# A change to a kernel

A Trainium2 kernel in raw Bass. Each change is traced through the code before it is run; then its result is given, and at the end why.

## The inputs

From the reference program:

~~~python
D_MODEL = 1024
BATCH = 1
SEQ = 512
DEPTH = 1
GRID_W = 64
CTX_LEN = 256
RET_HEADS = 8
RET_QK_DIM = 64
RET_V_DIM = 128
RET_QK_WIDTH = RET_HEADS * RET_QK_DIM
RET_V_WIDTH = RET_HEADS * RET_V_DIM
CHUNK = 128
ROPE_BASE = 10000.0
FOURIER_GROUPS = 4
FOURIER_GROUP_DIM = 128
FOURIER_WIDTH = FOURIER_GROUPS * FOURIER_GROUP_DIM
Q_OFF = 0
K_OFF = Q_OFF + RET_QK_WIDTH
V_OFF = K_OFF + RET_QK_WIDTH
G_OFF = V_OFF + RET_V_WIDTH
F_OFF = G_OFF + RET_V_WIDTH
IN_COLS = F_OFF + FOURIER_WIDTH
N_BRANCHES = 2
FFN_DIM = 2816
CONV_W = 3
N_MOD = 6
EPS = 1e-6
A_GROUPS = 8
A_WIDTH = 1024
A_GROUP_DIM = A_WIDTH // A_GROUPS
N_HEADS = 16
N_KV_HEADS = 4
HEAD_DIM = 64
B_WIDTH = N_HEADS * HEAD_DIM
KV_WIDTH = N_KV_HEADS * HEAD_DIM
WINDOW = 128
BLOCK = 128
N_EXPERTS = 16
CAPACITY_FACTOR = 2
D_EXPERT = 2048
OFF_U = 0
OFF_VA = OFF_U + A_WIDTH
OFF_Q = OFF_VA + A_WIDTH
OFF_K = OFF_Q + B_WIDTH
OFF_VB = OFF_K + KV_WIDTH
OFF_GATE = OFF_VB + KV_WIDTH
_drawn_inputs = setup_inputs
def setup_inputs(seed=0):
    out = dict(first_inputs(seed))
    for name, value in second_inputs(seed + 1).items():
        if name != "x":
            out[name + "_2"] = value
    return out
def setup_inputs(seed=0):
    import zlib
    import numpy as np
    out = dict(_drawn_inputs(seed))
    spreads = {}
    factors = {'b_mod': 4.787,
     'norm1_w': 4.223,
     'b_branch_gate': 8.0,
     'norm2_w': 3.28,
     'conv_b': 8.0,
     'ctx_2': 8.0,
     'c_ctx_2': 6.144,
     'b_ada_2': 5.752,
     'norm1_g_2': 8.0,
     'b_merge_gate_2': 8.0,
     'gmlp_ln_g_2': 8.0,
     'gmlp_ln_b_2': 8.0,
     'b_spatial_2': 8.0,
     'attn_sink_2': 8.0,
     'w_proj_b_2': 3.289,
     'norm2_g_2': 8.0}
    for name, (base, spread) in spreads.items():
        noise = np.random.default_rng([zlib.crc32(name.encode()), seed]).standard_normal(out[name].shape)
        drawn = base * np.exp(spread * noise) if base else spread * noise
        out[name] = __import__('jax').numpy.asarray(drawn.astype(out[name].dtype))
    for name, factor in factors.items():
        out[name] = (out[name] * factor).astype(out[name].dtype)
    return out
~~~

## The kernel

This version passes the check below. Parts that the changes do not touch are left out, as marked.

~~~python
from contextlib import ExitStack
import numpy as np
import concourse.bass as bass
from concourse import mybir
F32 = mybir.dt.float32
F32R = mybir.dt.float32r
ALU = mybir.AluOpType
ACT = mybir.ActivationFunctionType
AX = mybir.AxisListType
P = 128
D = 1024
KT = D // P
L = 512
TT = L // P
LC = 256
CT = LC // P
SLOTS = 6
RAW = 3
HIGH = 3
SLOT = 4096
EPS = 1e-6
H1, DK, DV = 8, 64, 128
FFN = 2816
FT = FFN // P
# ... lines 25 to 31 stand in the diff
PAIRS = NE // 2
FQ = DE // 512
STEPS = 4
PAIR_CHUNKS = 6 * STEPS
# ... lines 36 to 39 left out
CONST = {}
_n = 0
for _name, _w in (("ident", 128), ("swap1", 128), ("swap2", 128), ("mask", 256), ("iota", 64),
                  ("age", 4), ("modsel", 2), ("routesel", NE)):
    CONST[_name] = (_n, _n + _w)
# ... lines 45 to 50 stand in the diff
    def add(self, name, by, width=1):
        if width == 2 and len(self.units) % 2:
            self.units.append(None)
        i = len(self.tiles)
        assert name not in self.where, name
        nth = sum(1 for t in self.tiles if t[1] == by) + 1
        self.tiles.append((name, by, len(self.units), nth, width))
        self.where[name] = i
        self.units += [i] * width
    def bank(self, name):
        return self.tiles[self.where[name]][2] % 8
    def before(self, name):
        _, _, u, _, w = self.tiles[self.where[name]]
        need = {}
        for v in range(u, u + w):
            for back in range(v - 8, -1, -8):
                if self.units[back] is not None:
                    _, by, _, nth, _ = self.tiles[self.units[back]]
# ... lines 69 to 71 left out
def plan_banks():
# ... lines 73 to 171 left out
    rope("q2", 8)
# ... lines 173 to 177 left out
    for t in range(TT):
        b.add(("vb", t), "A")
    for i in range(2):
# ... lines 181 to 194 stand in the diff
    norm("n4")
    b.add("routeT", "A")
    b.add("router", "D")
# ... lines 198 to 209 left out
def build_two_blocks(nc, x, c, ctx, c_ctx, w_mod, b_mod, norm1_w, w_in, ret_decay_f, ret_decay_b,
# ... lines 211 to 218 left out
    with es:
        def sb(name, *shape):
            return es.enter_context(nc.sbuf_tensor(name, [P, *shape], F32))
# ... lines 222 to 225 left out
        slots, slots_r = zip(*(two_types(f"weights{i}", SLOT) for i in range(SLOTS)))
# ... lines 227 to 235 left out
        small = sb("small", 160)
        ps = es.enter_context(nc.psum_tensor("ps", [P, 8 * 512], F32))
        def const(name):
            a, b = CONST[name]
            return cst[:, a:b]
        ident = const("ident")
        eps_col = small[:, 0:1]
        def at(off, *dims, rounded=False):
            n = int(np.prod(dims))
            assert off + n <= AW, (off, n)
            v = (arena_r if rounded else arena)[:, off:off + n]
            if len(dims) == 2:
                v = v.rearrange("p (a b) -> p a b", a=dims[0])
            if len(dims) == 3:
                v = v.rearrange("p (a b c) -> p a b c", a=dims[0], b=dims[1])
            if len(dims) == 4:
                v = v.rearrange("p (a b c d) -> p a b c d", a=dims[0], b=dims[1], c=dims[2])
            return v
        def slot(i, k):
            return slots[i % SLOTS][:, :].rearrange("p (k n) -> p k n", k=k)
        names = """landed0 landed1 landed2 landed3 landed4 landed5 chunk_free tile_full freed_a freed_d consts_in
            vecs_in bcast_in dve_chain pool_chain ones_ready silu_ready mods_ready high_ready low_ready
# ... lines 258 to 265 stand in the diff
        FREED = {"A": S["freed_a"], "D": S["freed_d"]}
        def tile(name):
            w = banks.tiles[banks.where[name]][4]
            k = banks.bank(name)
            return ps[:, k * 512:k * 512 + 512 * w]
        filled = []
        def claim(pe, name):
            for by, count in banks.before(name):
                pe.wait_ge(FREED[by], count)
            return tile(name)
        def fill(name, last):
            assert banks.where[name] == len(filled), name
            filled.append(name)
            last.then_inc(S["tile_full"], 1)
        def wait_full(eng, name):
            eng.wait_ge(S["tile_full"], banks.where[name] + 1)
            return tile(name)
        evacuated = {"A": 0, "D": 0}
        def free(name, by, last):
            _, b, _, nth, _ = banks.tiles[banks.where[name]]
            evacuated[by] += 1
            assert b == by and nth == evacuated[by], name
            if last is None:
                nc.vector.sem_inc(FREED[by], 1)
            else:
                last.then_inc(FREED[by], 1)
        def wait_freed(eng, name):
            _, by, _, nth, _ = banks.tiles[banks.where[name]]
            eng.wait_ge(FREED[by], nth)
# ... lines 295 to 356 left out
        gate_split = split.index(chunk_at["m2", "gate", "a", 0])
        def high_slot(i):
            return HIGH + i % 2
        def next_splits(issued, name):
            n = chunk_at[name]
            ahead = [i for i, m in enumerate(split) if m > n][:1]
            upto = ahead[0] + 1 if ahead and split[ahead[0]] <= n + 2 else len([m for m in split if m <= n])
# ... lines 364 to 453 left out
        q2 = at(4096, KT, L)
        kdup = at(8192, NKV, L)
        krot = at(10240, 2, L)
        rope_cs2 = at(11264, 2, L)
        raw2 = at(12288, 2, L)
# ... lines 459 to 470 stand in the diff
        xe = at(12288, KT, P)
        y_sb = at(13312, D)
        rt_work = at(15360, L)
# ... lines 474 to 476 left out
        aff = at(17408, TT, NE)
# ... lines 478 to 484 left out
        decay = small[:, 8:24]
        sink = small[:, 24:40]
        ea = small[:, 64:80]
# ... lines 488 to 498 stand in the diff
            sp.dma_start(cst[:, :], consts).then_inc(S["consts_in"], 16)
            rows = [
                (0, V1["c"], c), (0, V1["c_ctx"], c_ctx), (0, V1["norm1"], norm1_w), (0, V1["norm2"], norm2_w),
# ... lines 502 to 512 left out
            for k, v in enumerate((ret_decay_f[0], ret_decay_b[0])):
                sp.dma_start(small[:, 8 + 8 * k:16 + 8 * k], v.partition_broadcast(P)).then_inc(S["bcast_in"], 16)
            sp.dma_start(small[:, 24:40], attn_sink_2[0].partition_broadcast(P)).then_inc(S["bcast_in"], 16)
# ... lines 516 to 531 left out
            def load(it, m):
# ... lines 533 to 538 left out
                sp.dma_start(slots[m % SLOTS][:, :], src).then_inc(S[f"landed{m % SLOTS}"], 16)
# ... lines 540 to 556 left out
        def _(pe):
# ... lines 558 to 811 left out
            for cc in range(TT):
                pe.wait_ge(S["ln_ready"], cc + 1)
                for g in range(NG):
                    t = claim(pe, ("mix", g)) if cc == 0 else tile(("mix", g))
                    last = pe.matmul(t[:, cc * P:(cc + 1) * P], va[:, cc, g * P:(g + 1) * P], ws_t[:, g, :],
                                     start=True, stop=True)
                    if cc == TT - 1:
                        fill(("mix", g), last)
            roped("q2", ("in2", 4), 0, 4, "swap2", raw2)
            roped("q2", ("in2", 5), 4, 4, "swap2", raw2, first=lambda: swap("q2", 3, "swap2", raw2))
            swap("q2", 7, "swap2", raw2)
            roped("k2", ("in2", 6), 0, 2, "swap2", raw2)
            swap("k2", 1, "swap2", raw2)
            token_tiles(("in2", 6), [("vb", t) for t in range(TT)], h_parts, c0=256, width=256)
# ... lines 826 to 877 stand in the diff
            pe.wait_ge(S["router_in"], 16)
            r = claim(pe, "routeT")
            for k in range(KT):
# ... lines 881 to 884 left out
            fill("routeT", last)
            r = claim(pe, "router")
# ... lines 887 to 894 left out
            pe.wait_ge(S["aff_ready"], 1)
# ... lines 896 to 899 left out
            pe.wait_ge(S["rank_ready"], 1)
# ... lines 901 to 904 left out
            pe.wait_ge(S["wsel_ready"], TT - 2)
# ... lines 906 to 925 left out
            def widen(it, j, first, full):
                wa, wb = expert_chunk(it, first + 2 * j, 2), expert_chunk(it, first + 2 * j + 1, 2)
                b0 = 0 if first == 0 else 4
# ... lines 929 to 992 left out
        def _(act_e):
# ... lines 994 to 1009 left out
            def norm_affine(m, dst, width, a, shift, high=None, nth=None):
                for k in range(KT + 1):
                    if k < KT:
                        act_e.wait_ge(S["scaled"], KT * m + k + 1)
                        A(dst[:, k, 0:width], dst[:, k, 0:width], ACT.Identity, bias=shift(k), scale=a(k)).then_inc(
# ... lines 1015 to 1017 left out
            def round_h(nth, k, high, src):
                act_e.wait_ge(S["h_plain"], KT * nth + k + 1)
                A(high(k, 0, src.shape[2]), src[:, k, :], ACT.Copy).then_inc(S["h_rounded"], 1)
            issued = [0]
            def prepare(name):
                for i in next_splits(issued, name):
# ... lines 1024 to 1027 left out
                    A(slots_r[high_slot(i)][:, 0:n], slots[sl][:, 0:n], ACT.Copy).then_inc(S["high_ready"], 1)
# ... lines 1029 to 1042 left out
            def branch_highs(tag, p):
                for k in range(branches[tag][p][1]):
                    A((h_high, h_low)[p][:, k, :], branch_views[tag][p][:, k, :], ACT.Copy).then_inc(
                        S["branch_high"], 1)
            def merge_gates(tag, vi):
                for i, (kind, part, nq) in enumerate(MERGE):
                    prepare((tag, kind, part, nq))
                    if kind == "gate":
                        first = 8 if (tag == "m1") == (part == "a") else 0
                        for n in range(4):
                            col = V1["b_gate"] + first + 4 * nq + n
                            copy_out((tag, "gate", part, nq, n), merge_views[tag]["ab".index(part)][:, 4 * nq + n, :],
                                     ACT.Sigmoid, bias=cols[:, vi, col:col + 1])
                    if i == 3:
                        if tag == "m1":
                            wait_freed(act_e, ("z", FG - 1))
                        else:
                            act_e.wait_ge(S["ya_ready"], NG)
                        branch_highs(tag, 0)
                    if i == 4:
# ... lines 1063 to 1069 stand in the diff
                        for k in range(KT):
                            act_e.wait_ge(S["merged_ready"], (0 if tag == "m1" else KT) + k + 1)
                            A(h_high[:, k, :], merge_views[tag][0][:, k, :], ACT.Copy).then_inc(S["merged_high"], 1)
                    if tag == "m1":
# ... lines 1074 to 1095 left out
            A(ea, decay, ACT.Exp).then_inc(S["decay_exp"], 1)
            act_e.wait_ge(S["decay_ready"], 1)
            for d in range(2):
                for t in range(CT):
                    c0 = CONST["age"][0] + 2 * d + t
                    A(ctxw[:, d, t, :], lg[:, 8 * d:8 * d + 8], ACT.Exp, scale=cst[:, c0:c0 + 1]).then_inc(
# ... lines 1102 to 1112 left out
            def decayed_queries(j):
# ... lines 1114 to 1116 left out
                A(qdec[:, 0, :], tpos, ACT.Exp, scale=qcol[:, 0, j:j + 1]).then_inc(S["table_in"], 1)
                A(qdec[:, 1, :], tpos, ACT.Exp, scale=qcol[:, 1, j:j + 1],
                  bias=qcol[:, 2, j:j + 1]).then_inc(S["table_in"], 1)
            def decay_table(h):
                if h >= 2:
                    wait_freed(act_e, ("s", h - 2, TT - 1))
                tb, c0, c1 = table[:, h % 2, :], (TT - 1) * P, TT * P
# ... lines 1124 to 1126 left out
                A(tb[:, c0:c1], tb[:, c0:c1], ACT.Exp).then_inc(S["table_exp"], 1)
# ... lines 1128 to 1170 left out
            def round_act(k):
                act_e.wait_ge(S["act_ready"], k + 1 if k < FT - 2 else FT)
                A(act_high(k), act[:, k, :], ACT.Copy).then_inc(S["act_high"], 1)
            for j in range(UPN):
                prepare(("up", j))
                for n in range(4):
                    f = 2 * j + n % 2 + (FT if n >= 2 else 0)
                    t = wait_full(act_e, ("up", j, n))
                    if j:
                        act_e.wait_ge(S["act_ready"], 2 * (j - 1) + 1 + n % 2)
                    A(conv[:, n, :], t, ACT.Identity, bias=cols[:, 2, 44 + f:45 + f],
                      scale=cols[:, 1, 44 + f:45 + f]).then_inc(S["conv_mid"], 1)
                for n in range(2):
                    wait_freed(act_e, ("up", j, n))
                    A(gelu_a[:, n, :], conv[:, n, :], ACT.Gelu_apprx_tanh).then_inc(S["gelu_ready"], 1)
# ... lines 1186 to 1211 left out
            for hh in range(2):
                prepare(("in2", 2 + hh))
                for t in range(TT):
                    copy_out(("va", hh, t), va[:, t, hh * 512:(hh + 1) * 512], ACT.Gelu_apprx_tanh)
                    if hh:
                        act_e.wait_ge(S["ln_stats"], t + 1)
                        A(stats[:, t, 14:15], stats[:, t, 13:14], ACT.Sqrt, bias=eps_col).then_inc(S["ln_root"], 1)
            for i in range(2):
                copy_out(("ws", i), ws_t[:, 4 * i:4 * i + 4, :].rearrange("p a b -> p (a b)"))
            for i in range(8):
                if i % 4 == 0:
                    prepare(("in2", 4 + i // 4))
                rope_raw("q2", i, 8 + i, raw2, HD ** -0.5)
# ... lines 1225 to 1229 left out
            act_e.wait_ge(S["q_ready"], 18)
            for t in range(TT):
                copy_out(("vb", t), vb[:, t, :], width=256)
# ... lines 1233 to 1261 stand in the diff
                    wait_spent(act_e, split[gate_split - 2])
                    wait_full(act_e, ("vc2", CT - 1))
                c = slice(q * SLOT // 4, (q + 1) * SLOT // 4)
                last = A(slots_r[high_slot(gate_split)][:, c], slots[split[gate_split] % RAW][:, c], ACT.Copy)
# ... lines 1266 to 1287 stand in the diff
                copy_out(("wt", q), wsel_t[:, q, :])
            def keep_gathered(it):
                for hh in range(2):
                    act_e.wait_ge(S["xe_full"], 2 * it + hh + 1)
                    A(xe[:, 4 * hh:4 * hh + 4, :].rearrange("p a b -> p (a b)"),
                      ps[:, (6 + hh) * 512:(7 + hh) * 512], ACT.Copy).then_inc(S["xe_ready"], 1)
            keep_gathered(0)
            for it in range(PAIRS):
                free_before = LOOP_FREE + it * PAIR_CHUNKS
                for n in range(FQ):
# ... lines 1298 to 1301 left out
                    A(hmid[:, n * 512:(n + 1) * 512], ps[:, n * 512:(n + 1) * 512], ACT.Silu).then_inc(
                        S["silu_done"], 1)
                for n in range(FQ):
                    act_e.wait_ge(S["hmt_full"], FQ * it + n + 1)
                    A(hmid_t[:, 4 * n:4 * n + 4, :].rearrange("p a b -> p (a b)"),
                      ps[:, n * 512:(n + 1) * 512], ACT.Copy).then_inc(S["hmt_ready"], 1)
# ... lines 1308 to 1310 left out
                for hh in range(2):
                    A(y_sb[:, hh * 512:(hh + 1) * 512], ps[:, (4 + hh) * 512:(5 + hh) * 512],
                      ACT.Copy).then_inc(S["y_ready"], 1)
# ... lines 1314 to 1318 left out
        def _(ve):
            chained = [0]
            def link(ins):
                chained[0] += 1
                ins.then_inc(S["dve_chain"], 1)
                ve.wait_ge(S["dve_chain"], chained[0])
# ... lines 1325 to 1327 left out
            def prepare(name):
                for i in next_splits(issued, name):
                    sl, n = split[i] % RAW, split_words(i)
                    ve.wait_ge(S["high_ready"], i + 1)
                    ve.tensor_tensor(slots_r[sl][:, 0:n], slots[sl][:, 0:n],
                                     slots_r[high_slot(i)][:, 0:n].bitcast(F32), ALU.subtract).then_inc(
# ... lines 1334 to 1387 left out
                free(name, "D", ve.tensor_tensor(dst.rearrange("p (h e) -> p h e", e=DV), t,
                                                 wide(negmean[:, 4:8].unsqueeze(2), P, 4, DV), ALU.add))
# ... lines 1390 to 1413 left out
                        free(name, "D", ve.tensor_tensor(v, t, v, ALU.mult))
# ... lines 1415 to 1427 left out
                    free(name, "D", ve.scalar_tensor_tensor(xT[:, n, :], t, cc[:, gate + n, 0:1], xT[:, n, :],
                                                            ALU.mult, ALU.add))
# ... lines 1430 to 1487 left out
            free("S", "D", ve.tensor_copy(state[:, :, :, :].rearrange("p d j e -> p (d j e)"), t))
# ... lines 1489 to 1520 left out
            for j in range(UPN):
                prepare(("up", j))
                for n in range(4):
                    f = 2 * j + n % 2 + (FT if n >= 2 else 0)
                    ve.wait_ge(S["conv_mid"], 4 * j + n + 1)
# ... lines 1526 to 1532 left out
                for n in range(2):
                    ve.wait_ge(S["gelu_ready"], 2 * j + n + 1)
                    ve.tensor_tensor(act[:, 2 * j + n, :], gelu_a[:, n, :], conv[:, 2 + n, :],
                                     ALU.mult).then_inc(S["act_ready"], 1)
# ... lines 1537 to 1560 left out
            for t in range(TT):
# ... lines 1562 to 1565 left out
                ve.bn_aggr(stats[:, t, 12:14], stats[:, t, 0:12]).then_inc(S["ln_stats"], 1)
                ve.wait_ge(S["ln_stats"], t + 1)
# ... lines 1568 to 1570 left out
                ve.wait_ge(S["ln_root"], t + 1)
                link(ve.reciprocal(stats[:, t, 14:15], stats[:, t, 14:15]))
                ve.scalar_tensor_tensor(va[:, t, :], va[:, t, :], stats[:, t, 14:15], ln_rows[:, 1, :],
                                        ALU.mult, ALU.add).then_inc(S["ln_ready"], 1)
            for g in range(NG):
                t = wait_full(ve, ("mix", g)).rearrange("p (c q) -> p c q", q=P)
                if g >= 2:
                    ve.wait_ge(S["ya_ready"], g - 1)
# ... lines 1579 to 1581 left out
            ve.wait_ge(S["ya_ready"], NG)
            for i in range(8):
                if i % 4 == 0:
                    prepare(("in2", 4 + i // 4))
                rope_sum("q2", i, 8 + i, rope_cs2, rsin2, rcos2, q2[:, i, :])
# ... lines 1587 to 1589 left out
                rope_sum("k2", i, 16 + i, rope_cs2, rsin2, rcos2, krot[:, i, :])
            ve.wait_ge(S["q_ready"], 18)
            for kv in range(NKV):
                for o in (0, 64):
# ... lines 1594 to 1599 stand in the diff
                    for o in (0, 64):
# ... lines 1601 to 1637 stand in the diff
                c = slice(q * SLOT // 4, (q + 1) * SLOT // 4)
                last = ve.tensor_tensor(slots_r[sl][:, c], slots[sl][:, c],
                                        slots_r[high_slot(gate_split)][:, c].bitcast(F32), ALU.subtract)
# ... lines 1641 to 1656 stand in the diff
            r = wait_full(ve, "router")[:, 0:TT * NE].rearrange("p (t e) -> p t e", e=NE)
            top = rt_small[:, 0:TT]
# ... lines 1659 to 1668 stand in the diff
                S["aff_ready"], 1)
            free("affT", "D", ve.tensor_copy(aff_t[0:NE, :], wait_full(ve, "affT")[0:NE, :]))
            wait_freed(ve, "affT")
            src = aff_t[0:NE, :]
            for i in range(CAP // 8):
                link(ve.max(top8[0:NE, :], src))
                link(ve.match_replace(out=rt_work[0:NE, :], in_to_replace=top8[0:NE, :], in_values=src,
                                      imm_value=-1.0))
                src = rt_work[0:NE, :]
            link(ve.tensor_tensor(chosen[0:NE, :], rt_work[0:NE, :], aff_t[0:NE, :], ALU.not_equal))
            link(ve.tensor_tensor_scan(rank[0:NE, :], chosen[0:NE, :], chosen[0:NE, :], 0.0, ALU.add, ALU.bypass))
            link(ve.tensor_tensor(rank[0:NE, :], rank[0:NE, :], chosen[0:NE, :], ALU.mult))
            ve.tensor_scalar(rank[0:NE, :], rank[0:NE, :], -1.0, None, ALU.add).then_inc(S["rank_ready"], 1)
# ... lines 1682 to 1689 left out
            ve.wait_ge(S["sel_ready"], TT)
            for t in range(2, TT):
                ve.tensor_tensor(wsel[:, t, :].rearrange("p (e j) -> p e j", e=NE),
                                 sel[:, t, :].rearrange("p (e j) -> p e j", e=NE),
                                 wide(aff[:, t, :].unsqueeze(2), P, NE, CAP), ALU.mult).then_inc(
                                     S["wsel_ready"], 1)
            for q in range(1, PAIRS, 2):
                free(("wt", q), "D", ve.tensor_copy(wsel_t[:, q, :], wait_full(ve, ("wt", q))))
            def add_scattered(it, b0):
                for d in range(KT):
                    ve.wait_ge(S["sc_full"], KT * it + d + 1)
                    b = b0 + d % 4
                    ve.scalar_tensor_tensor(xT[:, d, :], ps[:, b * 512:(b + 1) * 512],
                                            mod_cols2[:, 40 + d, 0:1], xT[:, d, :],
                                            ALU.mult, ALU.add).then_inc(S["x_added"], 1)
            for it in range(PAIRS):
                if it:
                    add_scattered(it - 1, 4)
                for n in range(FQ):
# ... lines 1709 to 1713 left out
                    ve.tensor_tensor(hmid[:, n * 512:(n + 1) * 512], hmid[:, n * 512:(n + 1) * 512],
                                     ps[:, (4 + n) * 512:(5 + n) * 512], ALU.mult).then_inc(S["hm_ready"], 1)
            add_scattered(PAIRS - 1, 0)
            for k in range(KT):
                w = cols[:, 3, V1["final"] + k:V1["final"] + k + 1]
                ve.wait_ge(S["x_added"], KT * (PAIRS - 1) + k + 1)
                ve.tensor_scalar(hT[:, k, :], xT[:, k, :], w, None, ALU.mult).then_inc(S["scaled"], 1)
            wait_freed(ve, "nf2")
            wait_full(ve, ("n4", "wide"))
            ve.reciprocal(recip[:, 0:TT], root[:, 0:TT]).then_inc(S["recip_ready"], 1)
            ve.wait_ge(S["recip_ready"], len(norm_tags))
            for t in range(TT):
                free(("ot", t, 1), "D", ve.tensor_scalar(out_sb[:, t, 512:1024], wait_full(ve, ("ot", t, 1)),
                                                         recip[:, t:t + 1], None, ALU.mult))
        @block.gpsimd
        def _(po):
# ... lines 1730 to 1733 left out
            def rope_cosines(tag, i, g, cs, rawbuf, rcosbuf):
# ... lines 1735 to 1737 left out
                po.tensor_tensor(rcosbuf[:, i % 2, :], rawbuf[:, i % 2, :], cs[:, 0, :], ALU.mult).then_inc(
# ... lines 1739 to 1749 left out
            def table_argument(h):
                if h >= 2:
                    wait_freed(po, ("s", h - 2, TT - 1))
                c0, c1 = (TT - 1) * P, TT * P
# ... lines 1754 to 1789 left out
                        po.tensor_tensor(a[:, k, :], a[:, k, :], b[:, k, :], ALU.add).then_inc(S["merged_ready"], 1)
# ... lines 1791 to 1824 left out
def shape_constants():
# ... lines 1826 to 1842 left out
    mask = np.zeros((P, 2, P), f)
# ... lines 1844 to 1891 left out
~~~

## The check

Each version is built for the chip and then run in the instruction-level simulator with its race detector on. The run must end, and the outputs must be finite and agree with the reference within bounds. A version can fail by a data race, a semaphore race, a deadlock, NaN or inf, wrong values, a read of memory that it has not written, or a refusal by the build. The simulator fills memory that was never written with NaN and refuses most reads of bytes that still belong to an earlier tile.

## Change 1, to the kernel above

~~~diff
--- before.py
+++ after.py
@@ -25,7 +25,7 @@
 UPN = FFN // 256
 FG = 4
 NH, NKV, HD = 16, 4, 64
-LAG = 2
+UNITS = NKV * TT
 NG = 8
 AW = 18100
 NE, DE, CAP = 16, 2048, 64
@@ -45,6 +45,16 @@
     _n += _w
 NCONST = _n
 MERGE = [(kind, part, nq) for kind in ("gate", "proj") for part in "ab" for nq in range(2)]
+def window(i):
+    n = i % TT
+    b0, b1 = max(n - 1, 0), min(n + 2, TT)
+    return i // TT, n, b0, b1, b1 - b0 + CT
+def masked(n):
+    return [(0, 0)] * (n > 0) + [(min(n, 1) + 1, 1)] * (n < TT - 1)
+ACT_TURNS = 3
+def turns_before(i, by):
+    return sum(min(window(j)[4], ACT_TURNS) if by == "A" else max(window(j)[4] - ACT_TURNS, 0)
+               for j in range(i))
 class Banks:
     def __init__(self):
         self.tiles, self.where, self.units = [], {}, []
@@ -181,14 +191,6 @@
         b.add(("kc2", i), "D")
     for t in range(CT):
         b.add(("vc2", t), "A")
-    for i in range(NH * TT + LAG):
-        if i < NH * TT:
-            b.add(("as", i), "A", 2)
-        if i >= LAG:
-            if (i - LAG) % 4 == 1 and i > LAG + 1:
-                b.add(("pv", (i - LAG) // 4 - 1), "D")
-            b.add(("at", i - LAG), "A", 2)
-    b.add(("pv", NH * TT // 4 - 1), "D")
     merge("m2")
     for n in range(KT):
         b.add(("out2", n), "D")
@@ -258,8 +260,9 @@
             loads_turn wsel_half merged_high merged_low branch_high branch_low act_high act_low h_plain
             h_rounded h4_ready sq_ready recip_ready scaled h_ready rope_cos rope_in q_ready kw_ready
             decay_ready qdec_ready dist_in table_in table_arg table_exp table_ready o_square g_ready
-            merged_ready conv_mid gelu_ready act_ready ln_ready ln_stats ln_root ya_ready row_max exp_done
-            p_scaled sink_exp kdup_ready router_in aff_ready rank_ready sel_ready wsel_ready
+            merged_ready conv_mid gelu_ready act_ready ln_ready ln_stats ln_root ya_ready exp_done
+            kdup_ready mask_ready as_half as_full nm_ready sink_arg sink_exp at_full at_kept_a at_kept_d
+            r_ready pv_full pv_free row_ready aff_exp router_in aff_ready rank_ready sel_ready wsel_ready
             xe_full xe_ready gate_full up_full silu_done hm_ready hmt_full hmt_ready y_ready sc_full x_added
             stored decay_exp stage2_in""".split()
         S = {n: es.enter_context(nc.semaphore(n)) for n in names}
@@ -459,12 +462,15 @@
         rcos2 = at(13312, 2, L)
         rsin2 = at(16384, 2, L)
         vb = at(11264, TT, NKV * HD)
-        kcdup = at(12288, NKV, LC)
-        vcx = at(10240, CT, NKV * HD)
-        NPB = 3
-        prob2 = at(13312, NPB, 640)
-        prob_ts = [at(15232, 5, 4, P), slots[high_slot(gate_split - 1)][:, 0:5 * 4 * P].rearrange(
-            "p (a b c) -> p a b c", a=5, b=4)]
+        kcdup = at(10240, NKV, LC)
+        vcx = at(12288, CT, NKV * HD)
+        spare, spare_r = slots[high_slot(gate_split - 1)], slots_r[high_slot(gate_split - 1)]
+        PW = 5 * P
+        probs2 = [at(15360 + PW * j, PW) for j in range(4)] + [spare[:, 4 * PW + PW * j:5 * PW + PW * j]
+                                                               for j in range(2)]
+        prob_ts = [at(12800, 4 * PW), spare[:, 0:4 * PW]]
+        mask_r = spare_r[:, 6 * PW:6 * PW + 2 * P].rearrange("p (m s) -> p m s", m=2)
+        ident_r = at(17920, P, rounded=True)
         h2_tok = at(0, TT, D)
         sel = at(4096, TT, D)
         wsel_t = at(8192, PAIRS, L)
@@ -488,11 +494,11 @@
         lg = small[:, 80:96]
         qcol = small[:, 96:108].rearrange("p (a b) -> p a b", a=3)
         ctxw = small[:, 112:144].rearrange("p (d t h) -> p d t h", d=2, t=CT)
-        neg_m = small[:, 144:148]
-        den = small[:, 148:152]
-        sink_e = small[:, 152:156]
+        nsink = small[:, 64:80]
+        neg_m, den, sink_e, rden, sink_t = (small[:, 80 + 8 * j:88 + 8 * j].rearrange("p (b r) -> p b r", b=2)
+                                            for j in range(5))
+        tops = small[:, 120:124].rearrange("p (b g) -> p b g", b=2)
         negmean = at(17536, 8)
-        row_top = at(17792, 4)
         block = es.enter_context(nc.Block())
         @block.sync
         def _(sp):
@@ -826,52 +832,99 @@
             pe.wait_ge(S["h_ready"], 5 * KT)
             feature_tiles(("in2", 6), [("kc2", i) for i in range(2)], hc2_parts, width=LC)
             token_tiles(("in2", 6), [("vc2", t) for t in range(CT)], hc2_parts, c0=256, width=256)
-            def item(i):
-                kv, n, r = i // 16, (i // 4) % 4, i % 4
-                return kv, n, r, max(n - 1, 0), min(n + 2, TT)
-            def att_scores(i):
-                kv, n, r, b0, b1 = item(i)
-                h = 4 * kv + r
-                o = 64 * (h % 2)
-                t = claim(pe, ("as", i))
-                lq = q2[o:o + 64, h // 2, n * P:(n + 1) * P]
-                pe.matmul(t[:, 512 - (b1 - b0) * P:512], lq, kdup[o:o + 64, kv, b0 * P:b1 * P],
-                          start=True, stop=True)
-                fill(("as", i), pe.matmul(t[:, 512:512 + LC], lq, kcdup[o:o + 64, kv, :],
-                                          start=True, stop=True))
-            def att_turn(i):
-                _, _, _, b0, b1 = item(i)
-                pe.wait_ge(S["p_scaled"], i + 1)
-                t = claim(pe, ("at", i))
-                nb = b1 - b0 + CT
-                o = (3 - (b1 - b0)) * P
+            def att_scores(i, p):
+                kv, n, b0, b1, nb = window(i)
+                w = (b1 - b0) * P
+                if i:
+                    pe.wait_ge(S["exp_done"], 4 * (i - 1) + 2 * p + 2)
+                heads = [(64 * g, 3 * 512 * p + g * nb * P) for g in range(2)]
+                for o, c in heads:
+                    local = pe.matmul(ps[:, c:c + w], q2[o:o + 64, 2 * kv + p, n * P:(n + 1) * P],
+                                      kdup[o:o + 64, kv, b0 * P:b1 * P], start=True, stop=False)
+                local.then_inc(S["as_half"], 1)
+                for o, c in heads:
+                    if len(masked(n)) == 2:
+                        t = ps[:, c:c + w].rearrange("p (b s) -> p b s", s=P)[:, 0:3:2, :]
+                        pe.matmul(t, ident_r, mask_r, start=False, stop=True)
+                    else:
+                        (b, m), = masked(n)
+                        pe.matmul(ps[:, c + b * P:c + b * P + P], ident_r, mask_r[:, m, :],
+                                  start=False, stop=True)
+                for j in range(2):
+                    for o, c in heads:
+                        whole = (c + w) // 512 == (c + w + P) // 512
+                        if whole and j:
+                            continue
+                        if j:
+                            pe.wait_ge(S["as_half"], 2 * i + p + 1)
+                        k0, k1 = j * P, LC if whole else (j + 1) * P
+                        last = pe.matmul(ps[:, c + w + k0:c + w + k1], q2[o:o + 64, 2 * kv + p, n * P:(n + 1) * P],
+                                         kcdup[o:o + 64, kv, k0:k1], start=True, stop=True)
+                        if k1 == LC:
+                            last.then_inc(S["as_full"], 1)
+            def att_turn(i, u):
+                nb = window(i)[4]
+                if u >= nb:
+                    return
+                pe.wait_ge(S["exp_done"], 4 * i + (4 * u + 3) // nb + 1)
+                if u >= 2 and u - 2 < ACT_TURNS:
+                    pe.wait_ge(S["at_kept_a"], turns_before(i, "A") + u - 1)
+                elif u >= 2:
+                    pe.wait_ge(S["at_kept_d"], turns_before(i, "D") + u - 1 - ACT_TURNS)
+                elif u == 0 and i:
+                    pe.wait_ge(S["at_kept_a"], turns_before(i, "A"))
+                    pe.wait_ge(S["at_kept_d"], turns_before(i, "D"))
+                elif u == 1 and i >= 2:
+                    pe.wait_ge(S["pv_free"], i - 1)
+                t = ps[:, (6 + u % 2) * 512:(7 + u % 2) * 512]
+                for x in range(4):
+                    r, b = divmod(4 * u + x, nb)
+                    last = pe.transpose(t[:, x * P:(x + 1) * P],
+                                        probs2[(4 * i + r) % 6][:, b * P:(b + 1) * P], ident)
+                last.then_inc(S["at_full"], 1)
+            def att_values(i):
+                kv, n, b0, b1, nb = window(i)
+                pe.wait_ge(S["at_kept_a"], turns_before(i + 1, "A"))
+                pe.wait_ge(S["at_kept_d"], turns_before(i + 1, "D"))
+                if i + 1 < UNITS:
+                    pe.wait_ge(S["at_kept_d"], turns_before(i + 1, "D") + 1)
+                else:
+                    pe.wait_ge(S["pv_free"], i)
+                t = ps[:, 7 * 512:8 * 512]
+                pt = prob_ts[i % 2][:, 0:4 * nb * P].rearrange("p (a g b q) -> p g b a q", a=2, g=2, b=nb)
                 for b in range(nb):
-                    last = pe.transpose(t[:, b * P:(b + 1) * P],
-                                        prob2[:, i % NPB, o + b * P:o + (b + 1) * P], ident)
-                fill(("at", i), last)
-            def att_values(g):
-                kv, n, _, b0, b1 = item(4 * g)
-                wait_freed(pe, ("at", 4 * g + 3))
-                t = claim(pe, ("pv", g))
-                nb = b1 - b0 + CT
-                for b in range(nb):
-                    vals = (vb[:, b0 + b, :] if b < b1 - b0 else vcx[:, b - (b1 - b0), :])
-                    for par in range(2):
-                        last = pe.matmul(t[64 * par:64 * par + 64, 0:256].rearrange("p (a q) -> p a q", a=2),
-                                         vals[:, kv * HD:(kv + 1) * HD], prob_ts[g % 2][:, b, par:4:2, :],
-                                         start=(b == 0), stop=(b == nb - 1))
-                fill(("pv", g), last)
+                    vals = vb[:, b0 + b, :] if b < b1 - b0 else vcx[:, b - (b1 - b0), :]
+                    for g in range(2):
+                        pe.matmul(t[64 * g:64 * g + 64, 0:256].rearrange("p (a q) -> p a q", a=2),
+                                  vals[:, kv * HD:(kv + 1) * HD], pt[:, g, b, :, :],
+                                  start=(b == 0), stop=(b == nb - 1))
+                pe.wait_ge(S["r_ready"], i + 1)
+                for a in range(2):
+                    for g in range(2):
+                        r = 2 * a + g
+                        last = pe.matmul(t[64 * g:64 * g + 64, 256 + a * P:256 + (a + 1) * P],
+                                         rden[:, i % 2, r:r + 1].broadcast_to([P, 64]), ident,
+                                         start=True, stop=True)
+                        if a == 1:
+                            last.then_inc(S["pv_full"], 1)
             pe.wait_ge(S["kdup_ready"], 1)
+            pe.wait_ge(S["mask_ready"], 2)
             wait_freed(pe, ("kc2", 1))
             wait_freed(pe, ("vc2", CT - 1))
-            for i in range(NH * TT + LAG):
-                if i < NH * TT:
-                    att_scores(i)
-                if i >= LAG:
-                    if (i - LAG) % 4 == 1 and i > LAG + 1:
-                        att_values((i - LAG) // 4 - 1)
-                    att_turn(i - LAG)
-            att_values(NH * TT // 4 - 1)
+            for i in range(UNITS + 2):
+                if i < UNITS:
+                    att_scores(i, 0)
+                if 0 < i <= UNITS:
+                    att_turn(i - 1, 0)
+                    att_turn(i - 1, 1)
+                if i < UNITS:
+                    att_scores(i, 1)
+                if 0 < i <= UNITS:
+                    for u in range(2, 5):
+                        att_turn(i - 1, u)
+                if i >= 2:
+                    att_values(i - 2)
+            pe.wait_ge(S["pv_free"], UNITS)
             merge("m2")
             out_proj("out2", "m2", 6, "n4")
             norm(6, "n4", L, k0=6)
@@ -1063,7 +1116,7 @@
                         if tag == "m1":
                             act_e.wait_ge(S["g_ready"], KT)
                         else:
-                            wait_freed(act_e, ("pv", NH * TT // 4 - 1))
+                            act_e.wait_ge(S["pv_free"], UNITS)
                         branch_highs(tag, 1)
                     if i == 7:
                         wait_full(act_e, (tag, "proj", "a", 1, 3))
@@ -1233,29 +1286,32 @@
             act_e.wait_ge(S["kdup_ready"], 1)
             for t in range(CT):
                 copy_out(("vc2", t), vcx[:, t, :], width=256)
-            def widths(i):
-                n = (i // 4) % 4
-                return (2 if n in (0, 3) else 3) * P
-            def att_exp(i):
-                h = 4 * (i // 16) + i % 4
-                w = widths(i)
-                act_e.wait_ge(S["row_max"], i + 1)
-                t = tile(("as", i))
-                if i >= NPB:
-                    wait_full(act_e, ("at", i - NPB))
-                if i >= 4:
-                    act_e.wait_ge(S["p_scaled"], i - 3)
-                free(("as", i), "A", A(prob2[:, i % NPB, 384 - w:640], t[:, 512 - w:768], ACT.Exp,
-                                       bias=neg_m[:, i % 4:i % 4 + 1], accum_out=den[:, i % 4:i % 4 + 1]))
-                A(sink_e[:, i % 4:i % 4 + 1], sink[:, h:h + 1], ACT.Exp,
-                  bias=neg_m[:, i % 4:i % 4 + 1]).then_inc(S["sink_exp"], 1)
-            def att_keep(i):
-                nb = widths(i) // P + CT
-                if i % 4 == 0 and i >= 8:
-                    wait_full(act_e, ("pv", i // 4 - 2))
-                t = wait_full(act_e, ("at", i))
-                free(("at", i), "A", A(prob_ts[i // 4 % 2][:, 0:nb, i % 4, :],
-                                       t[:, 0:nb * P].rearrange("p (b q) -> p b q", b=nb), ACT.Copy))
+            A(ident_r, ident, ACT.Copy).then_inc(S["mask_ready"], 1)
+            A(mask_r, const("mask").rearrange("p (m s) -> p m s", m=2), ACT.Copy).then_inc(S["mask_ready"], 1)
+            def att_exp(i, p):
+                kv, n, _, _, nb = window(i)
+                act_e.wait_ge(S["nm_ready"], 2 * i + p + 1)
+                for g in range(2):
+                    r = 2 * p + g
+                    c = 3 * 512 * p + g * nb * P
+                    j = 4 * i + r
+                    if j >= 6:
+                        before, rb = divmod(j - 6, 4)
+                        nbb = window(before)[4]
+                        upto = (rb * nbb + nbb - 1) // 4 + 1
+                        act_e.wait_ge(S["at_full"], sum(window(x)[4] for x in range(before)) + upto)
+                    if i >= 2:
+                        act_e.wait_ge(S["r_ready"], i - 1)
+                    A(probs2[j % 6][:, 0:nb * P], ps[:, c:c + nb * P], ACT.Exp,
+                      bias=neg_m[:, i % 2, r:r + 1], accum_out=den[:, i % 2, r:r + 1]).then_inc(S["exp_done"], 1)
+            def att_sink(i):
+                act_e.wait_ge(S["sink_arg"], i + 1)
+                act_e.wait_ge(S["exp_done"], 4 * i + 4)
+                A(sink_e[:, i % 2, :], sink_t[:, i % 2, :], ACT.Exp).then_inc(S["sink_exp"], 1)
+            def att_keep(i, u):
+                act_e.wait_ge(S["at_full"], sum(window(x)[4] for x in range(i)) + u + 1)
+                A(prob_ts[i % 2][:, 512 * u:512 * u + 512], ps[:, (6 + u % 2) * 512:(7 + u % 2) * 512],
+                  ACT.Copy).then_inc(S["at_kept_a"], 1)
             def gate_high(q):
                 if q == 0:
                     landed(act_e, order[split[gate_split]])
@@ -1266,22 +1322,25 @@
                 if q == 3:
                     last.then_inc(S["high_ready"], 1)
             issued[0] = gate_split + 1
-            for i in range(NH * TT + LAG):
+            for i in range(UNITS + 1):
+                if i:
+                    for u in range(ACT_TURNS):
+                        att_keep(i - 1, u)
+                if i < UNITS:
+                    att_exp(i, 0)
+                    att_exp(i, 1)
+                    att_sink(i)
                 if 2 <= i < 6:
                     gate_high(i - 2)
-                if i < NH * TT:
-                    att_exp(i)
-                if i >= LAG:
-                    att_keep(i - LAG)
-            wait_full(act_e, ("pv", NH * TT // 4 - 1))
+            act_e.wait_ge(S["pv_full"], 2 * UNITS)
             merge_gates("m2", 3)
             for nq in range(2):
                 prepare(("out2", nq))
             norm_squares(6, "n4", xT, L, lambda k: wait_freed(act_e, ("out2", k)))
             norm_affine(6, hT, L, lambda k: scale_a[:, 2, k:k + 1], lambda k: mod_cols2[:, 24 + k, 0:1])
             copy_out("routeT", rt_work)
-            act_e.wait_ge(S["row_max"], NH * TT + 1)
-            A(aff[:, :, :], aff[:, :, :], ACT.Exp).then_inc(S["exp_done"], 1)
+            act_e.wait_ge(S["row_ready"], 1)
+            A(aff[:, :, :], aff[:, :, :], ACT.Exp).then_inc(S["aff_exp"], 1)
             for t in range(TT):
                 copy_out(("ht", t, 0), h2_tok[:, t, 0:512])
             for q in range(0, PAIRS, 2):
@@ -1594,6 +1653,7 @@
                     last = ve.tensor_copy(kdup[o:o + 64, kv, :],
                                           krot[64 * (kv % 2):64 * (kv % 2) + 64, kv // 2, :])
             last.then_inc(S["kdup_ready"], 1)
+            ve.wait_ge(S["kdup_ready"], 1)
             for i in range(2):
                 t = wait_full(ve, ("kc2", i))
                 for kv in (2 * i, 2 * i + 1):
@@ -1601,37 +1661,40 @@
                         last = ve.tensor_copy(kcdup[o:o + 64, kv, :],
                                               t[64 * (kv % 2):64 * (kv % 2) + 64, 0:LC])
                 free(("kc2", i), "D", last)
-            mask_rows = const("mask").rearrange("p (m s) -> p m s", m=2)
-            def att_max(i):
-                n, h = (i // 4) % 4, 4 * (i // 16) + i % 4
-                w = (2 if n in (0, 3) else 3) * P
-                t = wait_full(ve, ("as", i))
-                if n == 0:
-                    v, m = t[:, 384:512], mask_rows[:, 1, :]
-                elif n == 3:
-                    v, m = t[:, 256:384], mask_rows[:, 0, :]
-                else:
-                    v, m = t[:, 128:512].rearrange("p (b s) -> p b s", s=P)[:, 0:3:2, :], mask_rows
-                link(ve.tensor_tensor(v, v, m, ALU.add))
-                link(ve.tensor_reduce(row_top[:, 0:1], t[:, 512 - w:768], AX.X, ALU.max))
-                if i >= 4:
-                    ve.wait_ge(S["sink_exp"], i - 3)
-                ve.tensor_scalar(neg_m[:, i % 4:i % 4 + 1], row_top[:, 0:1], sink[:, h:h + 1], -1.0,
-                                 ALU.max, ALU.mult).then_inc(S["row_max"], 1)
-            def att_scale(i):
-                n = (i // 4) % 4
-                w = (2 if n in (0, 3) else 3) * P
-                c0 = i % 4
+            link(ve.tensor_scalar(nsink, sink, -1.0, None, ALU.mult))
+            def att_max(i, p):
+                kv, _, _, _, nb = window(i)
+                c, h = 3 * 512 * p, 4 * kv + 2 * p
+                ve.wait_ge(S["as_full"], 4 * i + 2 * p + 2)
+                link(ve.tensor_reduce(tops[:, p, :],
+                                      ps[:, c:c + 2 * nb * P].rearrange("p (g s) -> p g s", g=2), AX.X, ALU.max))
+                if i >= 2:
+                    ve.wait_ge(S["sink_exp"], i - 1)
+                ve.scalar_tensor_tensor(neg_m[:, i % 2, 2 * p:2 * p + 2], tops[:, p, :], -1.0, nsink[:, h:h + 2],
+                                        ALU.mult, ALU.min).then_inc(S["nm_ready"], 1)
+                if p:
+                    ve.wait_ge(S["nm_ready"], 2 * i + 2)
+                    ve.tensor_tensor(sink_t[:, i % 2, :], neg_m[:, i % 2, :], sink[:, 4 * kv:4 * kv + 4],
+                                     ALU.add).then_inc(S["sink_arg"], 1)
+            def att_recip(i):
                 ve.wait_ge(S["sink_exp"], i + 1)
-                link(ve.tensor_tensor(row_top[:, 1:2], den[:, c0:c0 + 1], sink_e[:, c0:c0 + 1], ALU.add))
-                link(ve.reciprocal(row_top[:, 2:3], row_top[:, 1:2]))
-                p = prob2[:, i % NPB, 384 - w:640]
-                ve.tensor_scalar(p, p, row_top[:, 2:3], None, ALU.mult).then_inc(S["p_scaled"], 1)
-            def att_out(g):
-                kv, n = g // 4, g % 4
-                t = wait_full(ve, ("pv", g))
-                free(("pv", g), "D", ve.tensor_copy(q2[:, 2 * kv:2 * kv + 2, n * P:(n + 1) * P],
-                                                    t[:, 0:256].rearrange("p (a q) -> p a q", a=2)))
+                if i >= 2:
+                    ve.wait_ge(S["pv_full"], 2 * (i - 1))
+                link(ve.tensor_tensor(rden[:, i % 2, :], den[:, i % 2, :], sink_e[:, i % 2, :], ALU.add))
+                ve.reciprocal(rden[:, i % 2, :], rden[:, i % 2, :]).then_inc(S["r_ready"], 1)
+            def att_keep(i, u):
+                if u >= window(i)[4]:
+                    return
+                ve.wait_ge(S["at_full"], sum(window(x)[4] for x in range(i)) + u + 1)
+                ve.tensor_copy(prob_ts[i % 2][:, 512 * u:512 * u + 512],
+                               ps[:, (6 + u % 2) * 512:(7 + u % 2) * 512]).then_inc(S["at_kept_d"], 1)
+            def att_out(i):
+                kv, n = window(i)[:2]
+                t = ps[:, 7 * 512:8 * 512].rearrange("p (m a q) -> p m a q", m=2, a=2)
+                v = q2[:, 2 * kv:2 * kv + 2, n * P:(n + 1) * P]
+                ve.wait_ge(S["pv_full"], 2 * (i + 1))
+                link(ve.tensor_copy(v, t[:, 0, :, :]))
+                ve.tensor_tensor(v, v, t[:, 1, :, :], ALU.mult).then_inc(S["pv_free"], 1)
             def gate_low(q):
                 sl = split[gate_split] % RAW
                 ve.wait_ge(S["high_ready"], gate_split + 1)
@@ -1641,16 +1704,21 @@
                 if q == 3:
                     last.then_inc(S["low_ready"], 1)
             issued[0] = gate_split + 1
-            for i in range(NH * TT + LAG):
-                if 7 <= i < 11:
-                    gate_low(i - 7)
-                if i < NH * TT:
-                    att_max(i)
-                if 0 < i <= NH * TT:
-                    att_scale(i - 1)
-                if (i - LAG) % 4 == 2 and i > LAG + 2:
-                    att_out((i - LAG) // 4 - 1)
-            att_out(NH * TT // 4 - 1)
+            for i in range(UNITS + 2):
+                if 0 < i <= UNITS:
+                    att_recip(i - 1)
+                if i < UNITS:
+                    att_max(i, 0)
+                if 0 < i <= UNITS:
+                    att_keep(i - 1, 3)
+                if i < UNITS:
+                    att_max(i, 1)
+                if 0 < i <= UNITS:
+                    att_keep(i - 1, 4)
+                if i >= 2:
+                    att_out(i - 2)
+                if 6 <= i < 10:
+                    gate_low(i - 6)
             merged_tiles("m2")
             projected("out2", mod_cols2)
             norm_scale(6, "n4", xT, hT, L)
@@ -1659,10 +1727,10 @@
             link(ve.tensor_reduce(top, r, AX.X, ALU.max))
             free("router", "D", ve.tensor_tensor(aff, r, wide(top.unsqueeze(2), P, TT, NE), ALU.subtract))
             wait_freed(ve, "router")
-            ve.sem_inc(S["row_max"], 1)
+            ve.sem_inc(S["row_ready"], 1)
             for t in range(TT):
                 free(("ht", t, 1), "D", ve.tensor_copy(h2_tok[:, t, 512:1024], wait_full(ve, ("ht", t, 1))))
-            ve.wait_ge(S["exp_done"], 1)
+            ve.wait_ge(S["aff_exp"], 1)
             link(ve.tensor_reduce(rt_small[:, 4:8], aff, AX.X, ALU.add))
             link(ve.reciprocal(rt_small[:, 4:8], rt_small[:, 4:8]))
             ve.tensor_tensor(aff, aff, wide(rt_small[:, 4:8].unsqueeze(2), P, TT, NE), ALU.mult).then_inc(
~~~

### Trace

1. The diff, hunk by hunk.
 - Constants: `LAG` becomes `UNITS = 16`; helpers `window`, `masked`, `turns_before` appear.
 - `plan_banks`: the `as`/`at`/`pv` tiles go; attention addresses `ps` directly.
 - Semaphores: `row_max` and `p_scaled` go; 13 come (`as_half`, `nm_ready`, `at_full`, `pv_free`, ...).
 - Arena: `kcdup` 10240, `vcx` 12288, `prob_ts[0]` 12800, `probs2` 15360, `ident_r` 17920; the rest is in a spare high slot.
 - `small`: `nsink`, `neg_m`, `den`, `sink_e`, `rden`, `sink_t`, `tops` in columns 64 to 124.
 - PE: scores per head pair with the mask added by matmul, packed transposes, values plus a broadcast of the reciprocal.
 - Act: `mask_r`/`ident_r` copies, exps, sink exps, three keeps; waits on `pv_free`, `row_ready`.
 - DVE: one extra `kdup_ready` wait, maxima, reciprocals, remaining keeps, outputs; `row_ready` and `aff_exp` for the router.

2. Shapes. n=0: blocks 0..2, nb=4. n=1: 0..3, nb=5. n=2: 1..4, nb=5. n=3: 2..4, nb=4. `masked` gives (1,1); (0,0),(2,1); the same; (0,0). The removed code masked `384:512` with row 1 at n=0, `256:384` with row 0 at n=3, and blocks 0 and 2 otherwise. These are the same blocks.

3. Does a score matmul cross a bank? nb=5: head 0 local 0..384, head 1 local 640..1024. Head 0 context has `(384)//512 != (512)//512`, so it splits into 384..512 and 512..640. Head 1 context 1024..1280 is whole. nb=4: 0..256, 256..512 and 512..768, 768..1024. Pair 1 adds 1536. None crosses.

4. Do start flags spoil an accumulation? Each local has `start=True, stop=False`, then the mask adds with `start=False`; only afterwards do context matmuls set start in those banks. The Trainium skill's PSUM page says that flag clears bits, not data, and that `last_mm` has no effect, so the unmasked middle block without a stop keeps its sum. Mask product: ident transposed times mask gives mask[query, s]. The value written into the mask is left out; a finite one gives no 0*inf.

5. Do two row tiles meet in one bank? Head 0 uses partitions 0..63, head 1 uses 64..127. With nb=5 they meet only in bank 1 (and 4): head 1's local, then head 0's second context half. `pe.wait_ge(S["as_half"], 2 * i + p + 1)` stands before the latter, and `local.then_inc` sits on head 1's local, one per pair. The mask between uses all rows. Closed. The values and `rden` matmuls use column tiles with K=128, in different quadrants.

6. `as_full` counts: nb=4 gives two at j=0; nb=5 gives head 1 at j=0 and head 0 at j=1. Two per pair, so the wait `4 * i + 2 * p + 2` fits.

7. Old arena contents. `kcdup` lies on `krot` (10240..11264), read by the `kdup` copies; `ve.wait_ge(S["kdup_ready"], 1)` precedes the overwrite. `vcx` lies on `raw2`; Act waits `kdup_ready`, after `q_ready` 18. `prob_ts[0]` ends at 15360, `probs2[3]` at 17920, `ident_r` at 18048, below 18100. `kcdup` ends where `vb` starts, 11264; `vcx` ends at 12800. No live overlap is printed.

8. Spare slot: `prob_ts[1]` 0..2560, two `probs2` 2560..3840, `mask_r` 3840..4096, exactly `SLOT`. Act writes `mask_r` after `copy_out(("vc2", t), ...)`, hence after the last `in2` matmuls reading that slot. Both rounded tensors are written by Act Copy through rounded views, and PE waits `mask_ready` 2. The slot is rewritten by a later `prepare`, after `pv_full` 32.

9. `small`: `neg_m` to `rden` lie on `lg` and `qcol`, `sink_t` and `tops` on `ctxw`, `nsink` on `ea`; these serve the first block's decay. Columns 108 to 112 have no printed other owner.

10. Transpose turns. Four heads times nb blocks is 4nb, so nb turns of four. Wait `(4*u+3)//nb+1`: nb=5, u=2 gives block 11, head 2, three exps. Correct. Banks alternate 6, 7. u=2 waits for keep 0, u=3 for keep 1, u=4 for keep 2, all Act. u=0 of the next unit waits for all keeps, including DVE's u=4 in bank 6. The DVE branch under `u >= 2` is never reached and is not needed.

11. Bank 7 is shared with the outputs. Turn (i,1) runs in PE trip i+1, after `att_values(i-2)` in trip i; it waits `pv_free >= i-1`, which is that unit's release. `att_values(i)` in trip i+2 follows turn (i+1,3) and waits `turns_before(i+1,"D") + 1`, its keep. For i=15, no turn intervenes and `pv_free` 15 covers unit 14. Closed.

12. Can a keep overwrite `prob_ts[i%2]` while `att_values(i-2)` reads it? No explicit wait names that. The keep waits `at_full` of turn (i,0), issued after those matmuls. The Trainium skill's TensorE page says matmuls start and complete in program order, so that increment follows their reads.

13. `probs2` reuse, six deep: j=4i+3 replaces head 1 of unit i-1. With nb=5 `upto` = 9//4+1 = 3 turns, covering blocks 5..9. Right. `den` and `sink_e` wait for `r_ready >= i-1`; `neg_m` and `sink_t` for `sink_exp >= i-1`, after the exps; `rden` for `pv_full >= 2(i-1)`, two increments per unit.

14. Deadlock? Middle trip i=5.
 - PE: scores(5,0) needs exps of unit 4, pair 0; turn(4,0) needs DVE's keeps of unit 3 from DVE trip 4; turn(4,1) needs `pv_free` 3, unit 2's output, end of DVE trip 4, fed by PE trip 4. Then scores(5,1), turns 2..4, values(3).
 - Act: keeps of unit 4, released by turns 0..2; exps of unit 5 need at most turn(4,2), and `r_ready` 4 from DVE trip 4.
 - DVE: recip(4) needs Act's trip 4 sink; maxima of unit 5; keep(4,3) and keep(4,4), whose turns need only Act keeps; out(3).
 No cycle. First trip: no keeps, all waits skipped. Last: DVE out(14) in trip 16 needs values(14), which needs keep(15,3), earlier in that trip. `pv_free` reaches 16 in trip 17.
 The gate halves (Act trips 2..5, DVE trips 6..9) stay in order.

15. Bank conflicts between readers: DVE's max on banks 0..2 precedes Act's exps through `nm_ready`; pair 1 is in 3..5. In banks 6 and 7 each fill has one reader. `att_out` reads one PSUM operand per instruction. At entry `wait_freed` of `kc2` 1 and `vc2` 1 covers every earlier tile; at exit PE waits `pv_free` 16.

16. Values. `neg_m = min(-top, -sink)` equals minus the maximum. `den` plus exp(sink-m) is inverted, and ident turns `rden` into rden[q] on each of 64 rows; `att_out` multiplies after the value sum. Head r=2a+g goes to row half g, column 2kv+a, as in `q2`. Same arithmetic as normalizing first.

17. Bookkeeping. `fill` and `free` names shorten consistently. Tile banks after attention may move; the code that enters the expert loop's fixed banks is partly left out, so that stays an unseen risk. `row_ready` and `aff_exp` each have one producer and a wait for 1.

18. No fault is found. The riskiest access is the bank 7 hand-over between turns, values and outputs; `pe.wait_ge(S["pv_free"], i - 1)`, the `turns_before(i + 1, "D") + 1` wait and, for i=15, `pe.wait_ge(S["pv_free"], i)` close it. The forecast is a pass, with remaining doubt in the left-out mask value and expert entry.

Verdict before the run: it passes the check (chance of passing: 82 in 100).

### Result

The version passed the check. It also gave the right result on a Trainium2 chip.

## Why change 1 passed

A near version failed with a data race:

~~~text
PsumBankConflict: PSUM bank conflict (core 0): DVE READ(ps) and the earlier PE WRITE(ps) both use PSUM bank 7, partitions 0-31, and nothing orders them: the earlier instruction is PE instruction #5527 and engine DVE is only synchronized with PE instructions through #5526.
Prior Instruction I-7080 :  PE Matmult wait:S[at_kept_d]>=24 out=[dt.float32@ps_set+3584:[[4096, 64], [1, 256]]] in=[dt.float32@weights3_set:[[4096, 128], [1024, 2], [1, 128]], dt.float32@arena_set+11968:[[18100, 128], [1, 64]]] start_tensor_calc=True stop_tensor_calc=False tile_size=(128, 64) tile_position=(0, 0) 
[cut]
~~~

From that version to this one:

~~~diff
--- before.py
+++ after.py
@@ -889,4 +889,6 @@
                 if i + 1 < UNITS:
                     pe.wait_ge(S["at_kept_d"], turns_before(i + 1, "D") + 1)
+                else:
+                    pe.wait_ge(S["pv_free"], i)
                 t = ps[:, 7 * 512:8 * 512]
                 pt = prob_ts[i % 2][:, 0:4 * nb * P].rearrange("p (a g b q) -> p g b a q", a=2, g=2, b=nb)
~~~

The riskiest place is bank 7, shared by the odd turns and the value products. For units 0 to 14, `att_values(i)` is shielded indirectly: it waits for the keep of turn (i+1, 3). Turn (i+1, 1), earlier on PE, has already waited for `pv_free` of unit i-1 where one exists.

Unit 15 has no following turn, so the added line `pe.wait_ge(S["pv_free"], i)` waits for 15, meaning unit 14's `att_out` has finished reading.

The near version lacks only that `else`. Its message fits unit 15's first value matmul:
- `at_kept_d` 24 is `turns_before(16, "D")`, 4 x (1+2+2+1).
- `ps` offset 3584 is 7 x 512.
- `arena` 11968 is 11264 + 2 x 256 + 3 x 64, which is `vb` block 2, kv 3.

DVE was synchronized only through #5526, the write is #5527, and the reader is likely unit 14's `att_out`, which waits for `pv_full` 30. The message does not name the DVE instruction.

The deciding rule is the message's, and the Trainium skill's PSUM page agrees: two engines must not touch one bank and quadrant at once. The near version on a chip is not run. This version passed on both simulator and chip.

The trace in hindsight. Step 11 decided it: "no turn intervenes and `pv_free` 15 covers unit 14" is the very wait the near version lacks.

Step 14 is false where it speaks of "keep(4,3) and keep(4,4)" and of "turns 2..4". Unit 4 has n=0 and nb=4, so turn and keep 4 return at once. "Need only Act keeps" is false too: turn (4,3) also waits for `exp_done` 20. "All waits skipped" is false for the first trip: DVE still waits for `as_full` 2 and 4, and Act for `nm_ready`, `sink_arg` and `exp_done`; only the waits on earlier units are skipped. The absence of a cycle still holds.

Steps 4 and 17 rested on left-out lines (mask value, expert entry). The pass settles both for this kernel.

To carry over. When a PSUM bank passes between producers through waits attached to the next loop item, check the last item, which has no successor to carry the wait, and find the line that orders it after the previous reader.
